# A change to a kernel

A Trainium2 kernel in raw Bass. Each change is traced through the code before it is run; then its result is given, and at the end why.

## The inputs

From the reference program:

~~~python
D_MODEL = 2048
BATCH = 1
SEQ = 512
DEPTH = 1
D_PLE = 256
RMS_EPS = 1e-6
POOL_WINDOWS = (2, 4, 8, 16)
N_POOL_GROUPS = 4
POOL_GROUP_DIM = 128
D_POOL = N_POOL_GROUPS * POOL_GROUP_DIM
N_HEADS = 12
QK_NOPE_DIM = 128
QK_ROPE_DIM = 64
QK_HEAD_DIM = QK_NOPE_DIM + QK_ROPE_DIM
V_HEAD_DIM = 128
Q_LORA_RANK = 512
KV_LORA_RANK = 512
D_ATTN = N_HEADS * V_HEAD_DIM
ROPE_THETA = 10000.0
Q_BLOCK = 128
D_MIX = D_POOL + D_ATTN
D_IN = D_POOL + Q_LORA_RANK + KV_LORA_RANK + QK_ROPE_DIM
PEER_HEADS = 8
PEER_N_KEYS = 128
PEER_N_EXPERTS = PEER_N_KEYS * PEER_N_KEYS
PEER_TOPK = 16
PEER_HALF_DIM = 128
PEER_QUERY_DIM = 2 * PEER_HALF_DIM
PEER_TOKEN_CHUNK = 128
PEER_V_SCALE = 0.5
kernel_name = "hymba_pool_mla_peer_block"
_drawn_inputs = setup_inputs
def setup_inputs(seed: int = 0) -> dict:
    key = jax.random.key(seed)
    ks = jax.random.split(key, 24)
    f32 = jnp.float32
    nrm = lambda k, shape, sc: jax.random.normal(k, shape, f32) * sc
    gain = lambda k, shape: 1.0 + 0.02 * jax.random.normal(k, shape, f32)
    L = DEPTH
    return {
        "x": jax.random.normal(ks[0], (BATCH, SEQ, D_MODEL), f32),
        "p": jax.random.normal(ks[1], (DEPTH, BATCH, SEQ, D_PLE), f32),
        "positions": jnp.broadcast_to(jnp.arange(SEQ, dtype=jnp.int32), (BATCH, SEQ)),
        "mix_norm_g": gain(ks[2], (L, D_MODEL)),
        "w_in": nrm(ks[3], (L, D_MODEL, D_IN), D_MODEL ** -0.5),
        "pool_w": nrm(ks[4], (L, N_POOL_GROUPS, POOL_GROUP_DIM, POOL_GROUP_DIM), POOL_GROUP_DIM ** -0.5),
        "pool_scale": gain(ks[5], (L, D_POOL)),
        "q_norm_g": gain(ks[6], (L, Q_LORA_RANK)),
        "w_uq": nrm(ks[7], (L, Q_LORA_RANK, N_HEADS * QK_HEAD_DIM), Q_LORA_RANK ** -0.5),
        "kv_norm_g": gain(ks[8], (L, KV_LORA_RANK)),
        "w_ukv": nrm(ks[9], (L, KV_LORA_RANK, N_HEADS * (QK_NOPE_DIM + V_HEAD_DIM)), KV_LORA_RANK ** -0.5),
        "w_o": nrm(ks[10], (L, D_MIX, D_MODEL), D_MIX ** -0.5),
        "ffn_norm_g": gain(ks[11], (L, D_MODEL)),
        "peer_wq": nrm(ks[12], (L, D_MODEL, PEER_HEADS * PEER_QUERY_DIM), D_MODEL ** -0.5),
        "peer_sub_keys": nrm(ks[13], (L, PEER_HEADS, 2, PEER_N_KEYS, PEER_HALF_DIM), PEER_HALF_DIM ** -0.5),
        "peer_u": nrm(ks[14], (L, PEER_N_EXPERTS, D_MODEL), D_MODEL ** -0.5),
        "peer_v": nrm(ks[15], (L, PEER_N_EXPERTS, D_MODEL), PEER_V_SCALE),
        "ple_norm_g": gain(ks[16], (L, D_MODEL)),
        "ple_w_gate": nrm(ks[17], (L, D_MODEL, D_MODEL), D_MODEL ** -0.5),
        "ple_w_proj": nrm(ks[18], (L, D_PLE, D_MODEL), D_PLE ** -0.5),
        "final_norm_g": gain(ks[19], (D_MODEL,)),
    }
def setup_inputs(seed=0):
    import zlib
    import numpy as np
    out = dict(_drawn_inputs(seed))
    spreads = {}
    factors = {'pool_scale': 18.488,
     'q_norm_g': 5.738,
     'kv_norm_g': 4.477,
     'ple_norm_g': 64.0,
     'final_norm_g': 8.472,
     'ffn_norm_g': 5.907}
    for name, (base, spread) in spreads.items():
        noise = np.random.default_rng([zlib.crc32(name.encode()), seed]).standard_normal(out[name].shape)
        drawn = base * np.exp(spread * noise) if base else spread * noise
        out[name] = __import__('jax').numpy.asarray(drawn.astype(out[name].dtype))
    for name, factor in factors.items():
        out[name] = (out[name] * factor).astype(out[name].dtype)
    return out
~~~

## The kernel

This version passes the check below. Parts that the changes do not touch are left out, as marked.

~~~python
from contextlib import ExitStack
import concourse.bass as bass
import numpy as np
from concourse import mybir
F32 = mybir.dt.float32
F32R = mybir.dt.float32r
BF16 = mybir.dt.bfloat16
U32 = mybir.dt.uint32
I32 = mybir.dt.int32
ALU = mybir.AluOpType
ACT = mybir.ActivationFunctionType
AX = mybir.AxisListType
P = 128
T = 512
D = 2048
DC = D // P
TC = T // P
EPS = 1e-6
HEADS = 12
LC = 512 // P
# ... lines 21 to 27 left out
TD = 384
TCD = TD // P
# ... lines 30 to 47 left out
U_PROJ = U_PEER + N_PEER
U_GATE = U_PROJ + 2
C_IDENT, C_IOTA, C_MASK, C_DUP = 0, 128, 256, 384
C_GAIN = 512
G_MIX, G_FFN, G_PLE, G_FIN, G_Q, G_KV, G_POOL = (C_GAIN + o for o in (0, 16, 32, 48, 64, 68, 72))
N_GAIN = 76
# ... lines 54 to 62 left out
G_MIX = ROWS // PER_G
def build_block(nc, x_t, p_t, positions, gains, consts, rope_cols, pool_inv, w_in, pool_w, w_head, w_v,
                w_o, w_q, keys, u_t, u_rows, v, w_proj, w_gate, out_t):
    ctx = ExitStack()
    with ctx:
# ... lines 68 to 81 left out
        x2_hi = at("x2_hi", two, [P, TC, DC, P], F32R)
        x2_lo = at("x2_lo", two + 32 * K, [P, TC, DC, P], F32R)
        ident = at("ident", rest, [P, P])
        iota = at("iota", rest + 512, [P, P])
        ones = at("ones", rest + K, [P, P])
        ident_b = at("ident_b", rest + K + 512, [P, P], BF16)
        mask_b = at("mask_b", rest + K + 768, [P, P], BF16)
        gain = at("gain", rest + 2 * K, [P, N_GAIN])
# ... lines 90 to 94 left out
        rinv = at("rinv", rest + 3 * K, [P, T])
        table = at("table", rest + 5 * K, [P, T])
        acc = table
        x_rows = at("x_rows", rest + 7 * K, [P, D])
# ... lines 99 to 113 left out
        l_hi = [at(f"l_hi{i}", two + 16 * K * i, [P, LC, T], F32R) for i in range(2)]
        l_lo = [at(f"l_lo{i}", two + 16 * K * i + 8 * K, [P, LC, T], F32R) for i in range(2)]
        sq_l = at("sq_l", two + 32 * K, [P, LC, T])
        rinv_l = at("rinv_l", two + 42 * K, [P, T])
# ... lines 118 to 162 left out
        row_acc = at("row_acc", one + 35 * K, [P, D])
        row = [at(f"row{i}", o, [P, D]) for i, o in enumerate((two + 24 * K, two + 56 * K, one + 43 * K, one + 51 * K))]
# ... lines 165 to 168 left out
        proj = at("proj", one, [P, DC, T])
        g_pre = at("g_pre", one + 56 * K, [P, T])
        g_sig = at("g_sig", one + 58 * K, [P, T])
        g_mul = at("g_mul", one + 60 * K, [P, T])
        bank = [ctx.enter_context(nc.psum_tensor(f"bank{i}", [P, T], F32)) for i in range(8)]
        def sem(name):
            return ctx.enter_context(nc.semaphore(name))
# ... lines 176 to 190 left out
        stat_sum, stat_var, stat_std, stat_inv = (sem(f"stat_{n}") for n in ("sum", "var", "std", "inv"))
# ... lines 192 to 223 left out
        acc_step = sem("acc_step")
# ... lines 225 to 245 left out
        e_scaled, e_gelu, e_gated, e_hi, e_ready = (
            sem(f"e_{n}") for n in ("scaled", "gelu", "gated", "hi", "ready"))
# ... lines 248 to 250 left out
        row_in = [sem(f"row_in{i}") for i in range(4)]
        row_done = sem("row_done")
        acc_zero = sem("acc_zero")
        dots_gelu, mix_ready = sem("dots_gelu"), sem("mix_ready")
        acc_turned, acc_added = sem("acc_turned"), sem("acc_added")
        p_in = sem("p_in")
        p_hi, p_ready = sem("p_hi"), sem("p_ready")
        x3_hi_ready, x3_ready, h3_sq = (sem(f"x3_{n}") for n in ("hi", "ready", "sq"))
# ... lines 259 to 264 stand in the diff
        ROPE_STEPS = 11
        ACC = DC + 1
        def a_slot(m, par):
            return m if m or not par else GROUP
        def head_block(j):
            return j if j < HEAD_HALF else j - HEAD_HALF + 8
        def chunk(tensor, n):
            if isinstance(n, int):
                return tensor[:, n, :]
            return tensor[:, bass.ds(n, 1), :].rearrange("p a t -> p (a t)")
        def tokens(ap):
            return ap.rearrange("p (t k) -> p t k", k=P)
# ... lines 277 to 290 left out
        def _(sp):
            def load_unit(u, halves, parts=(0, 1)):
                for s in parts:
                    if not isinstance(u, int) or u > 0:
                        sp.wait_ge(lo_ready, 2 * u - 1 + s)
                    dst, src = halves(s)
                    sp.dma_start(dst, src).then_inc(raw_loaded[s], 16)
# ... lines 298 to 303 left out
            sp.dma_start(gain[:, :], gains).then_inc(small_in, 16)
            for i in range(4):
                if i < 2:
                    load_unit(0, packed(w_in, 0), parts=(i,))
                sp.dma_start(h[:, 4 * i:4 * i + 4, :], x_t[:, 4 * i:4 * i + 4, :]).then_inc(x_in[i], 16)
            sp.dma_start(ident[:, :], consts[:, C_IDENT:C_IDENT + P]).then_inc(const_in, 16)
            sp.dma_start(iota[:, :], consts[:, C_IOTA:C_IOTA + P]).then_inc(const_in, 16)
            sp.dma_start(mask_f[:, :], consts[:, C_MASK:C_MASK + P]).then_inc(const_in, 16)
            sp.dma_start(dup[:, :], consts[:, C_DUP:C_DUP + P]).then_inc(const_in, 16)
            sp.dma_start(rope_c[:, :], rope_cols).then_inc(const_in, 16)
            sp.dma_start(p_inv[:, :, :], pool_inv).then_inc(const_in, 16)
            sp.dma_start(pool_wt[:, :, :], pool_w).then_inc(const_in, 16)
            sp.dma_start(pos_i[:, :], positions.to_broadcast([P, T])).then_inc(const_in, 16)
            with sp.Fori(1, N_IN) as n:
# ... lines 318 to 324 left out
            sp.wait_ge(pool_mixed, 4)
            for i in range(4):
                sp.dma_start(h[:, 4 * i:4 * i + 4, :], x_t[:, 4 * i:4 * i + 4, :]).then_inc(x_again, 16)
            sp.wait_ge(zeros_made, 1)
            for n in range(2, HEADS):
                load_unit(n + U_HEAD, head_w(n))
                if n - 2 < 2 * PUT_TB:
                    b, half = divmod(n - 2, 2)
                    sp.dma_start(g_dram[b, :, 64 * half:64 * half + 64, :],
                                 zeros[:, :].rearrange("p (i t) -> p i t", t=TB)).then_inc(zeros_stored, 16)
            with sp.Fori(0, DC) as n:
                load_unit(n + U_WO, packed(w_o, n))
            load_unit(U_WQ, packed(w_q, 0))
            sp.wait_ge(weights_used, U_WQ)
            sp.dma_start(k_all[:, :, :], keys).then_inc(keys_in, 16)
            load_unit(U_WQ + 1, packed(w_q, 1))
            with sp.Fori(1, PH) as i:
# ... lines 342 to 346 left out
            def store_block(b, s):
                sp.wait_ge(g_out, (TB // OH) * 2 * (b + 1))
                sp.dma_start(g_dram[b + PUT_TB], g_blk[s][:, :, :]).then_inc(g_stored[s], 16)
            with sp.Fori(0, ONE_TB // 2 - 2) as b2:
# ... lines 351 to 358 left out
            for s in range(2):
                sp.wait_ge(g_stored[s], 16 * (ONE_TB // 2))
            sp.wait_ge(gates_put, 16 * TOPK * PH)
            sp.wait_ge(spill_stored, 16 * N_GROUPS)
            def load_g(g, par):
                sp.dma_start(g_tile[par][:, :, :, :],
                             g_dram[:, :, bass.ds(g * GROUP, GROUP), :].rearrange("b j i t -> j b i t")
                             ).then_inc(g_in[par], 16)
                sp.dma_start(h_pre[par][:, :], h_dram[g]).then_inc(h_in[par], 16)
            def peer_group(g, par, first=False, last=False):
# ... lines 369 to 374 left out
                elif not last:
                    sp.wait_ge(e_gated, GROUP * g)
# ... lines 377 to 383 left out
            with sp.Fori(1, N_GROUPS // 2 - 1) as g2:
                peer_group(2 * g2, 0)
                peer_group(2 * g2 + 1, 1)
            peer_group(N_GROUPS - 2, 0)
            sp.wait_ge(row_done, 2 * ROWS)
            sp.dma_start(pt[:, :, :], p_t).then_inc(p_in, 16)
            peer_group(N_GROUPS - 1, 1, last=True)
            for n in range(2):
# ... lines 392 to 400 stand in the diff
            def passes(out, blk, slot, m_hi, m_lo, first, last):
                pe.matmul(out, w_hi[slot][:, blk, :], m_hi, start=first, stop=False)
                pe.matmul(out, w_hi[slot][:, blk, :], m_lo, start=False, stop=False)
                return pe.matmul(out, w_lo[slot][:, blk, :], m_hi, start=False, stop=last)
            def half_in(u, s):
                pe.wait_ge(lo_ready, 2 * u + 1 + s)
            def unit(u, slot, out, x_hi, x_lo, before=None, quarter_done=None):
                for b in range(16):
                    if b % 8 == 0:
                        half_in(u, b // 8)
                    if before:
                        before(b)
                    mm = passes(out, b, slot, x_hi(b), x_lo(b), b == 0, b == 15)
                    if b == 15:
                        mm.then_inc(weights_used, 1)
# ... lines 416 to 423 left out
            def unit_x1(u, slot, k, **more):
                unit(u, slot, bank[k][:, :], all_x1(x1_hi), all_x1(x1_lo), **more)
            def unit_x2(u, slot, k, **more):
                unit(u, slot, tokens(bank[k][:, :]), all_x2(x2_hi), all_x2(x2_lo), **more)
            def unit_dense(u, slot, k, **more):
                unit(u, slot, tokens(bank[k][:, 0:TD]), dense_x2(x2_hi), dense_x2(x2_lo), **more)
# ... lines 430 to 434 left out
            def x_sum(quarter):
                if quarter == 1:
                    pe.wait_ge(pool_step, DC - 1)
                    pe.matmul(bank[7][:, :], ones[:, :], x_acc[:, :], start=True, stop=True).then_inc(stat_sum, 1)
            unit_x1(1, 1, 1, quarter_done=x_sum)
            with pe.Fori(1, 3) as i:
                in_unit(2 * i, 0)
                in_unit(2 * i + 1, 1)
            def latent_sum(i):
                pe.wait_ge(lat_sq, i + 1)
                pe.wait_ge(stat_var, i + 1)
                for c in range(LC):
                    mm = pe.matmul(bank[7][:, :], ones[:, :], sq_l[:, c, :], start=(c == 0), stop=(c == LC - 1))
                mm.then_inc(stat_sum, 1)
            latent_sum(0)
            with pe.Fori(0, 2) as i:
# ... lines 451 to 458 left out
            def project(part, u, slot, out, lat):
                for c in range(LC):
                    blk = head_block(LC * part + c)
                    if blk % 8 == 0:
                        half_in(u, blk // 8)
                    mm = passes(out[:, :], blk, slot, l_hi[lat][:, c, :], l_lo[lat][:, c, :], c == 0, c == LC - 1)
                mm.then_inc((q_done, r_done, weights_used)[part], 1)
            def scores(hd):
                pe.wait_ge(act_proj, 2 * hd + 2)
                pe.wait_ge(dve_proj, hd + 1)
                for t in range(TC):
                    n = (t + 1) * P
                    ts = slice(t * P, n)
# ... lines 472 to 476 left out
            def turn_probs(hd, t):
# ... lines 478 to 483 left out
                for c in range(t + 1):
                    mm = pe.transpose(out[:, c * P:(c + 1) * P], prob[:, t * (t + 1) // 2 + c, :], ident[:, :])
                mm.then_inc(turned, 1)
            def mix_head(hd, par):
# ... lines 488 to 490 left out
                for c in range(TC):
                    mm = pe.matmul(bank[6][:, c * P:T], v_h[par][:, c, :], prob_t[:, c, c * P:T],
                                   start=(c == 0), stop=(c == TC - 1))
                mm.then_inc(mixed, 1)
# ... lines 495 to 508 left out
            pe.wait_ge(lat_ready, 2 * LC)
# ... lines 510 to 515 left out
            def values(n):
                slot = (U_V + n) % 2
                for t in range(TC):
                    ts = slice(t * P, (t + 1) * P)
# ... lines 520 to 524 left out
                    for c in range(LC):
                        if t == 0 and c % 2 == 0:
                            half_in(U_V + n, c // 2)
# ... lines 528 to 531 left out
                        mm = pe.matmul(out, l_lo[1][:, c, ts], hi_c, start=False, stop=(c == LC - 1))
                    mm.then_inc(v_made if t < TC - 1 else weights_used, 1)
# ... lines 534 to 545 left out
            with pe.Fori(0, (HEADS - 2) // 2) as i:
# ... lines 547 to 560 left out
            with pe.Fori(1, DC // 2) as i:
# ... lines 562 to 564 left out
            def key_scores(n, k):
                pe.wait_ge(q_ready, n + 1)
                for t in range(TC):
                    mm = pe.matmul(bank[2 + k][:, t * P:(t + 1) * P], q_f[k][:, t * P:(t + 1) * P],
                                   chunk(k_all, n), start=True, stop=True)
                mm.then_inc(s_done, 1)
            pe.wait_ge(x2_ready, DC)
            unit_x2(U_WQ, U_WQ % 2, 0)
            pe.wait_ge(acc_step, ACC)
            pe.matmul(bank[7][:, :], ones[:, :], acc[:, :], start=True, stop=True).then_inc(stat_sum, 1)
# ... lines 575 to 591 left out
            with pe.Fori(2, PH) as hd:
# ... lines 593 to 595 left out
            def sparse_rows(i):
                if i >= 2:
                    pe.wait_ge(rows_out, i - 1)
                for j in range(4):
                    out = bank[6 + i % 2][:, j * P:(j + 1) * P]
                    pe.matmul(out, x2_hi[:, TCD, 4 * i + j, :], ident_r[:, :], start=True, stop=False)
                    mm = pe.matmul(out, x2_lo[:, TCD, 4 * i + j, :], ident_r[:, :], start=False, stop=True)
                mm.then_inc(rows_made, 1)
# ... lines 604 to 611 left out
            pe.matmul(bank[2][:, 0:2], rinv[:, TD:T], ident[:, 0:2], start=True, stop=True).then_inc(col_made, 1)
# ... lines 613 to 617 left out
            for i in range(3):
                for t in range(1, TCD):
                    mm = pe.transpose(bank[i][:, t * P:(t + 1) * P],
                                      sel[i][:, t, :, :].rearrange("p h k -> p (h k)"), ident[:, :])
                mm.then_inc(hk_turned, 1)
            for e in range(6, ALONE):
                alone(e)
            def g_group(q, s, first=False):
                pe.wait_ge(oh_g, q + 1)
                for half in range(2):
# ... lines 628 to 630 left out
                    for t in range(4):
                        o = 4 * half + t
                        mm = pe.matmul(out[:, t * P:(t + 1) * P], one_ij[s][:, 1, o, :], one_g[s][:, o, :],
                                       start=True, stop=True)
                    mm.then_inc(g_done, 1)
# ... lines 636 to 640 left out
            def turn_acc(i):
                if i >= 2:
                    pe.wait_ge(acc_added, i - 1)
                for j in range(4):
                    c = 4 * i + j
                    mm = pe.transpose(bank[6 + i % 2][:, j * P:(j + 1) * P], row_acc[:, c * P:(c + 1) * P], ident[:, :])
                mm.then_inc(acc_turned, 1)
            g_block(0, 0)
            g_block(1, 1)
            with pe.Fori(1, ONE_TB // 2 - 1) as b2:
# ... lines 651 to 658 left out
            def second_product(g, par, q, u, slot, first=False):
                if q == 0:
                    pe.wait_ge(e_ready, GROUP * g + GROUP)
                half_in(u, 0)
                half_in(u, 1)
                for c in range(4):
                    if not (first and q == 0):
                        pe.wait_ge(v_added, 16 * g + 4 * q - 3 + c)
                    for m in range(GROUP):
                        a = a_slot(m, par)
                        mm = passes(bank[2 + c][:, 0:TD], 4 * m + c, slot, a_hi[a][:, :], a_lo[a][:, :],
                                    m == 0, m == GROUP - 1)
                    mm.then_inc(v_done if c < 3 else weights_used, 1)
# ... lines 672 to 685 left out
            with pe.Fori(1, N_GROUPS // 2 - 1) as g2:
# ... lines 687 to 691 left out
            for n in range(DC):
                u, b = U_PROJ + n // 8, n % 8 * 2
                if n % 4 == 0:
                    half_in(u, n // 4 % 2)
# ... lines 696 to 698 left out
                    pe.wait_ge(v_added, 16 * N_GROUPS - 5 + n)
                for c in range(2):
                    mm = passes(bank[n % 4][:, :], b + c, u % 2, pt_hi[:, c, :], pt_lo[:, c, :], c == 0, c == 1)
                mm.then_inc(weights_used if n % 8 == 7 else proj_done, 1)
            pe.wait_ge(x3_ready, DC)
            pe.wait_ge(act_proj_out, DC // 2)
            pe.wait_ge(dve_proj_out, DC // 2)
            unit_x2(U_GATE, U_GATE % 2, 0)
# ... lines 707 to 718 stand in the diff
                for s in halves:
                    act.wait_ge(raw_loaded[s], 16 * u + 16)
                    if s == 0 and not (isinstance(u, int) and u < 2):
                        act.wait_ge(weights_used, u - 1)
                    act.activation(w_hi[slot][:, 8 * s:8 * s + n, :], raw[s][:, 0:n, :], ACT.Copy)\
                       .then_inc(hi_ready, 1)
            def alone():
# ... lines 726 to 732 stand in the diff
                    hi(0, 0, halves=(i,))
                act.wait_ge(x_in[i], 16)
                for c in range(4 * i, 4 * i + 4):
                    act.activation(x1_hi[:, c, :], h[:, c, :], ACT.Copy, scale=gain[:, c:c + 1])\
                       .then_inc(x1_hi_ready, 1)
                if i == 3:
                    hi(1, 1)
                for c in range(4 * i, 4 * i + 4):
# ... lines 741 to 747 stand in the diff
            def latent_sq(i):
                act.wait_ge(in_out, 4 * i + 4)
                act.activation(sq_l[:, :, :], z[:, 4 * i:4 * i + 4, :], ACT.Square).then_inc(lat_sq, 1)
            def latent_hi(i):
                for c in range(LC):
                    act.wait_ge(lat_norm, 4 * i + c + 1)
# ... lines 754 to 767 stand in the diff
            act.activation(key_r[:, :], bank[6][:, :], ACT.Copy).then_inc(key_ready, 1)
            hi(U_HEAD0, U_HEAD0 % 2, n=HEAD_HALF)
            def head_q(hd):
                act.wait_ge(q_done, hd + 1)
                act.activation(q_n[:, :], bank[0][:, :], ACT.Copy, scale=SCALE).then_inc(act_proj, 1)
            def head_k(u):
                act.wait_ge(weights_used, u + 1)
# ... lines 775 to 791 left out
            def head(hd, slot, n=HEAD_HALF):
                u = hd + U_HEAD
                hi(u + 1, 1 - slot, n=n)
# ... lines 795 to 800 left out
            hi(U_V, U_V % 2)
            head_q(0)
            head_k(U_HEAD0)
            for n in range(1, N_V):
                hi(U_V + n, (U_V + n) % 2)
            for g in range(4):
                act.wait_ge(pool_mixed, g + 1)
                act.activation(x1_hi[:, g, :], bank[6 + g % 2][:, :], ACT.Copy,
                               scale=gain[:, G_POOL - C_GAIN + g:G_POOL - C_GAIN + g + 1]).then_inc(pool_hi, 1)
            hi(U_HEAD + 1, (U_HEAD + 1) % 2, n=HEAD_HALF)
            head_exp(0)
            with act.Fori(0, (HEADS - 2) // 2) as i:
# ... lines 813 to 818 left out
            def residual_out(n, k):
                hi(n + U_WO + 1, (U_WO + 1 + k) % 2)
                alone()
                act.wait_ge(h_ready, n + 1)
                act.activation(chunk2(x2_hi, n), tokens(chunk(h, n)), ACT.Copy,
                               scale=gain[:, bass.ds(n + G_FFN - C_GAIN, 1)])\
                   .then_inc(x2_hi_ready, 1)
                if not isinstance(n, int):
                    alone()
                    act.wait_ge(acc_step, n)
                act.activation(bank[2 + k][:, :], chunk(h, n), ACT.Square).then_inc(h_sq, 1)
            residual_out(0, 0)
            residual_out(1, 1)
            with act.Fori(1, DC // 2) as i:
# ... lines 833 to 839 left out
                act.wait_ge(gate_in, hd + 1)
                act.activation(b_exp[:, :, :], b_exp[:, :, :], ACT.Exp).then_inc(gate_exp, 1)
            def spill(n, k, u):
                if not isinstance(n, int) or n >= 1:
                    alone()
                    act.wait_ge(spill_stored, 16 * n)
                act.wait_ge(weights_used, u + 1)
                act.activation(h_out[:, :], bank[4 + k][:, 0:TD], ACT.Copy).then_inc(spill_out, 1)
# ... lines 848 to 854 stand in the diff
                u = 4 * i + U_WQ - 2
                hi(u + 1, (U_WQ + 1) % 2)
                score_out(2 * i - 1, 1)
                hi(u + 2, U_WQ % 2)
                spill(2 * i - 2, 0, u + 1)
                hi(u + 3, (U_WQ + 1) % 2)
                score_out(2 * i, 0)
                hi(u + 4, U_WQ % 2)
# ... lines 863 to 865 left out
            with act.Fori(2, PH) as i:
# ... lines 867 to 872 left out
            for e in range(ALONE):
                hi(U_ALONE + e + 1, (U_ALONE + e + 1) % 2)
# ... lines 875 to 894 left out
            def g_block(b, s, last=False):
                g_evict(b, s, 0)
                hi(b + U_BLOCK + 1, (U_BLOCK + 1 + s) % 2, halves=(0,))
                g_evict(b, s, 1)
                hi(b + U_BLOCK + 1, (U_BLOCK + 1 + s) % 2, halves=(1,))
# ... lines 900 to 905 left out
            with act.Fori(1, ONE_TB // 2 - 1) as b2:
# ... lines 907 to 921 left out
            def third_hi(c):
                act.wait_ge(v_added, 16 * (N_GROUPS - 1) + c + 1)
                act.wait_ge(acc_added, c // 4 + 1)
                act.activation(x2_hi[:, :, c, :], tokens(h[:, c, :]), ACT.Copy,
                               scale=gain[:, G_PLE - C_GAIN + c:G_PLE - C_GAIN + c + 1]).then_inc(x3_hi_ready, 1)
                if c >= 2:
                    act.wait_ge(acc_step, ACC + c)
                act.activation(sq_h[c % 2][:, :], h[:, c, :], ACT.Square).then_inc(h3_sq, 1)
            def peer_group(g, par, first=False, last=False):
                p = g * GROUP + 1
                if first:
                    hi(peer_unit(g, 1), peer_slot(1, par))
                    act.wait_ge(g_done, 2 * (TB // OH) * ONE_TB)
                    gelu(0)
                    hi(peer_unit(g, 2), peer_slot(2, par))
                    gated_hi(0, a_slot(0, par))
                    activate(p, a_slot(1, par))
                else:
                    hi(peer_unit(g, 1), peer_slot(1, par))
                    activate(p, a_slot(1, par))
                    hi(peer_unit(g, 2), peer_slot(2, par))
                activate(p + 1, a_slot(3, par))
                activate(p + 2, a_slot(2, par))
                if not last:
                    hi(peer_unit(g, 3), peer_slot(3, par))
                    activate(p + 3, a_slot(0, 1 - par))
                for q in range(4):
                    k = 4 + q - (1 if last else 0)
                    hi(peer_unit(g, k), peer_slot(k, par))
# ... lines 951 to 955 left out
            with act.Fori(1, G_DOT // 2) as g2:
# ... lines 957 to 960 left out
            with act.Fori(G_DOT // 2, N_GROUPS // 2 - 1) as g2:
# ... lines 962 to 965 left out
            for c in range(2):
                act.activation(pt_hi[:, c, :], pt[:, c, :], ACT.Copy).then_inc(p_hi, 1)
            peer_group(N_GROUPS - 1, 1, last=True)
            hi(U_PROJ + 1, (U_PROJ + 1) % 2)
            for n in range(0, DC, 2):
                if n == 8:
                    hi(U_GATE, U_GATE % 2)
# ... lines 973 to 979 stand in the diff
                act.wait_ge(gate_pre, n + 1)
                act.activation(g_sig[:, :], g_pre[:, :], ACT.Sigmoid).then_inc(gate_sig, 1)
                alone()
                act.wait_ge(h_end, n + 1)
                act.activation(bank[2 + k][:, :], chunk(h, n), ACT.Square).then_inc(end_sq, 1)
            act.wait_ge(gate_pre, 1)
# ... lines 986 to 996 stand in the diff
                for s in halves:
                    dve.wait_ge(hi_ready, 2 * u + s + 1)
# ... lines 999 to 1009 stand in the diff
                if c % 4 == 0 and c < 8:
                    lo(0, 0, halves=(c // 4,))
                dve.wait_ge(x1_hi_ready, c + 1)
                dve.scalar_tensor_tensor(x1_lo[:, c, :], h[:, c, :], gain[:, c:c + 1],
                                         x1_hi[:, c, :].bitcast(F32), ALU.mult, ALU.subtract).then_inc(x1_ready, 1)
            lo(1, 1)
            dve.wait_ge(const_in, 16 * 8)
            dve.tensor_copy(ident_b[:, :], ident[:, :]).then_inc(consts_done, 1)
# ... lines 1018 to 1029 left out
            rope_do(dve.tensor_copy(ang[:, :], pos_i[:, :]))
            rope_do(dve.tensor_scalar(ang[:, :], ang[:, :], rope_c[:, 0:1], None, ALU.mult))
            rope_do(dve.tensor_scalar(turn[:, :], ang[:, :], 1 / two_pi, magic, ALU.mult, ALU.add))
            rope_do(dve.tensor_scalar(turn[:, :], turn[:, :], -magic, None, ALU.add))
            for c in (c1, c2, c3):
                rope_do(dve.scalar_tensor_tensor(ang[:, :], turn[:, :], -c, ang[:, :], ALU.mult, ALU.add))
            rope_do(dve.tensor_scalar(ang[:, :], ang[:, :], rope_c[:, 1:2], None, ALU.add))
            rope_do(dve.tensor_scalar(turn[:, :], ang[:, :], float(np.float32(np.pi)), -two_pi, ALU.is_gt, ALU.mult))
# ... lines 1038 to 1049 stand in the diff
                                             rinv_l[:, :], ALU.mult, ALU.mult).then_inc(lat_norm, 1)
                for c in range(LC):
                    dve.wait_ge(lat_hi, 4 * i + c + 1)
                    dve.tensor_tensor(l_lo[i][:, c, :], z[:, 4 * i + c, :], l_hi[i][:, c, :].bitcast(F32),
                                      ALU.subtract).then_inc(lat_ready, 1)
            in_evict(0, 0)
            with dve.Fori(0, 2) as i:
                lo(2 * i + 2, 0)
# ... lines 1058 to 1063 left out
            with dve.Fori(0, 2) as i:
# ... lines 1065 to 1070 left out
            dve.tensor_tensor(key_p[:, :], z[:, 8, :], table[:, :], ALU.mult).then_inc(key_turned, 1)
# ... lines 1072 to 1078 left out
            def head_rv(hd):
                dve.wait_ge(r_done, hd + 1)
                dve.scalar_tensor_tensor(q_r[:, :], bank[1][:, :], SCALE, table[:, :], ALU.mult, ALU.mult)\
# ... lines 1082 to 1098 left out
            def head_softmax(hd):
# ... lines 1100 to 1104 left out
                dve.reciprocal(row_inv[:, :], row_sum[:, :]).then_inc(sum_inv, 1)
                dve.wait_ge(sum_inv, hd + 1)
                for t in range(TC):
                    a = t * (t + 1) // 2
                    pt_ = prob[:, a:a + t + 1, :]
                    dve.tensor_scalar(pt_, pt_, row_inv[:, t:t + 1], None, ALU.mult).then_inc(prob_ready, 1)
# ... lines 1111 to 1115 left out
            for g in range(4):
                dve.wait_ge(pool_hi, g + 1)
                dve.scalar_tensor_tensor(x1_lo[:, g, :], bank[6 + g % 2][:, :],
                                         gain[:, G_POOL - C_GAIN + g:G_POOL - C_GAIN + g + 1],
                                         x1_hi[:, g, :].bitcast(F32), ALU.mult, ALU.subtract).then_inc(y_ready, 1)
# ... lines 1121 to 1130 left out
            with dve.Fori(0, (HEADS - 2) // 2) as i:
# ... lines 1132 to 1137 left out
            def acc_clear():
                dve.memset(acc[:, :], 0.0).then_inc(acc_step, 1)
            def acc_add(a, n, b, squares):
                dve.wait_ge(squares, n + 1)
                dve.wait_ge(acc_step, ACC * a + n + 1)
                dve.tensor_tensor(acc[:, :], acc[:, :], bank[b][:, :], ALU.add).then_inc(acc_step, 1)
            acc_clear()
            dve.wait_ge(x_again, 64)
            with dve.Fori(0, DC // 2) as i:
                for k in range(2):
# ... lines 1148 to 1150 left out
                    dve.tensor_tensor(chunk(h, n), bank[k][:, :], chunk(h, n), ALU.add).then_inc(h_ready, 1)
                    dve.wait_ge(x2_hi_ready, n + 1)
                    dve.scalar_tensor_tensor(chunk2(x2_lo, n), tokens(chunk(h, n)),
                                             gain[:, bass.ds(n + G_FFN - C_GAIN, 1)],
                                             chunk2(x2_hi, n).bitcast(F32), ALU.mult, ALU.subtract)\
# ... lines 1156 to 1170 left out
            def query_out(n, k, u):
                dve.wait_ge(weights_used, u + 1)
                dve.tensor_tensor(q_f[k][:, :], bank[k][:, :], rinv[:, :], ALU.mult).then_inc(q_ready, 1)
# ... lines 1174 to 1192 left out
            def best_pairs(step):
                step(dve.tensor_tensor(cand[:, :, :, :],
                                       t_v[0][:, :, :].unsqueeze(3).to_broadcast([P, TC, TOPK, TOPK]),
                                       t_v[1][:, :, :].unsqueeze(2).to_broadcast([P, TC, TOPK, TOPK]), ALU.add),
                     max_next=True)
                top16(step, b_v, b_pos, cand[:, :, :, :].rearrange("p t a b -> p t (a b)"), cand_cut, TOPK * TOPK)
            def keys_and_gates(step, hd):
# ... lines 1200 to 1209 left out
                for p in range(2):
                    ins = dve.tensor_tensor(
                        picked[p][:, :, :].rearrange("p (t k) m -> p t k m", t=TC),
                        pick[p][:, :, :].rearrange("p (t k) m -> p t k m", t=TC),
                        t_if[p][:, :, :].unsqueeze(2).to_broadcast([P, TC, TOPK, TOPK]), ALU.mult)
                step(ins)
                dve.wait_ge(gate_exp, hd + 1)
                step(dve.tensor_reduce(b_sum[:, :], b_exp[:, :, :], AX.X, ALU.add))
                step(dve.reciprocal(b_inv[:, :], b_sum[:, :]))
# ... lines 1219 to 1226 left out
                for p in range(2):
                    dve.tensor_reduce(chosen(p), picked[p][:, :, :].rearrange("p (t k) m -> p t k m", t=TC),
                                      AX.X, ALU.add)
                dve.tensor_tensor(of_head(put_gate), b_exp[:, 0, :], b_inv[:, 0:1].to_broadcast([P, TOPK]), ALU.mult)
                step(dve.tensor_tensor(chosen(2), b_exp[:, :, :], b_inv[:, :].unsqueeze(2).to_broadcast([P, TC, TOPK]),
                                       ALU.mult))
                i_of, j_of = chosen(0), chosen(1)
                dve.scalar_tensor_tensor(of_head(expert), i_of[:, TCD, :], float(NK), j_of[:, TCD, :], ALU.mult, ALU.add)
                dve.scalar_tensor_tensor(pair_e[:, 0, :], j_of[:, 0, :], float(NK * TB),
                                         rope_c[:, 2:3].to_broadcast([P, TOPK]), ALU.mult, ALU.add)
# ... lines 1237 to 1243 stand in the diff
            with dve.Fori(1, PH) as i:
                u = 4 * i + U_WQ - 2
                step, k = step_by_step(PER_TOPK * (i - 1))
                lo(u + 1, (U_WQ + 1) % 2)
                half_topk(step, 2 * i - 2, 0)
                query_out(2 * i, 0, u)
                lo(u + 2, U_WQ % 2)
                half_topk(step, 2 * i - 1, 1)
# ... lines 1252 to 1272 left out
            def row_dot(k, b, loads):
                dve.wait_ge(row_in[b], 16 * loads)
                dve.scalar_tensor_tensor(row[b][:, :], row[b][:, :], 1.0, x_rows[:, :], ALU.mult, ALU.mult,
                                         accum_out=column(dots, k)).then_inc(row_done, 1)
            def row_mix(k, b, loads):
                dve.wait_ge(row_in[b], 16 * loads)
                dve.wait_ge(row_done, k + ROWS)
                dve.scalar_tensor_tensor(row_acc[:, :], row[b][:, :], column(mix, k), row_acc[:, :],
                                         ALU.mult, ALU.add).then_inc(row_done, 1)
# ... lines 1282 to 1288 left out
            def one_hots(q, s, first=False):
# ... lines 1290 to 1296 left out
                dve.tensor_tensor(one_g[s][:, :, :], one_ij[s][:, 0, :, :],
                                  hk_t[:, 2, bass.ds(OH * q + P, OH)].unsqueeze(2).to_broadcast([P, OH, NK]), ALU.mult)\
# ... lines 1299 to 1313 left out
            def scale(j, m, par, n, u=None, b=None):
# ... lines 1315 to 1320 left out
                dve.tensor_tensor(h_s[:, :], scores[:, 0:TD], rinv[:, 0:TD], ALU.mult).then_inc(e_scaled, 1)
            def gate(j, m, par, n):
                dve.wait_ge(e_gelu, j + 1)
                dve.wait_ge(g_in[par], 16 * n + 16)
                dve.tensor_tensor(h_a[:, :].rearrange("p (b t) -> p b t", t=TB),
                                  h_g[:, :].rearrange("p (b t) -> p b t", t=TB), g_tile[par][:, :, m, :], ALU.mult)\
# ... lines 1327 to 1334 left out
            def add_acc(i):
                dve.wait_ge(acc_turned, i + 1)
                hc = h[:, 4 * i:4 * i + 4, TD:T]
                dve.tensor_tensor(hc, tokens(bank[6 + i % 2][:, :]), hc, ALU.add).then_inc(acc_added, 1)
            def peer_group(g, g2, par, first=False, last=False, rows=lambda s: None, turn=False):
# ... lines 1340 to 1371 left out
                for q in range(4):
                    k = 3 + q - (1 if last else 0)
                    lo(peer_unit(g, k + 1), peer_slot(k + 1, par), halves=(0,))
                    for c in range(4):
# ... lines 1376 to 1380 left out
                        dve.tensor_tensor(hc, bank[2 + c][:, 0:TD], hc, ALU.add).then_inc(v_added, 1)
# ... lines 1382 to 1389 left out
            def third_lo(c):
                dve.wait_ge(x3_hi_ready, c + 1)
                dve.scalar_tensor_tensor(x2_lo[:, :, c, :], tokens(h[:, c, :]),
                                         gain[:, G_PLE - C_GAIN + c:G_PLE - C_GAIN + c + 1],
                                         x2_hi[:, :, c, :].bitcast(F32), ALU.mult, ALU.subtract).then_inc(x3_ready, 1)
# ... lines 1395 to 1403 left out
            with dve.Fori(1, G_DOT // 2) as g2:
# ... lines 1405 to 1408 left out
            dve.tensor_tensor(mix[:, :], mix[:, :], gate_rows[:, :], ALU.mult).then_inc(mix_ready, 1)
            dve.wait_ge(mix_ready, 1)
            with dve.Fori(G_DOT // 2, N_GROUPS // 2 - 1) as g2:
# ... lines 1412 to 1418 left out
            peer_group(N_GROUPS - 1, N_GROUPS // 2 - 1, 1, last=True)
            lo(U_PROJ + 1, (U_PROJ + 1) % 2)
            for n in range(1, DC, 2):
                if n == 9:
                    lo(U_GATE, U_GATE % 2)
                if n % 8 == 7:
                    dve.wait_ge(weights_used, U_PROJ + n // 8 + 1)
                else:
# ... lines 1427 to 1433 stand in the diff
                    lo(n + U_GATE + 1, (U_GATE + 1 + k) % 2)
                dve.wait_ge(weights_used, n + U_GATE + 1)
                dve.tensor_tensor(g_pre[:, :], bank[k][:, :], rinv[:, :], ALU.mult).then_inc(gate_pre, 1)
                dve.wait_ge(gate_sig, n + 1)
                dve.tensor_tensor(g_mul[:, :], g_sig[:, :], chunk(proj, n), ALU.mult).then_inc(gate_mul, 1)
                dve.wait_ge(gate_mul, n + 1)
# ... lines 1440 to 1454 stand in the diff
            for c in range(1, DC):
                pool.wait_ge(sq_ready, c + 1)
                if c > 1:
                    pool.wait_ge(pool_step, c - 1)
                pool.tensor_tensor(x_acc[:, :], sq_x[:, 0, :] if c == 1 else x_acc[:, :], sq_x[:, c, :], ALU.add)\
                    .then_inc(pool_step, 1)
            steps = [0]
            def win_do(ins):
# ... lines 1463 to 1465 left out
            for g, w in enumerate(WINDOWS):
# ... lines 1467 to 1470 left out
                for e in range(g + 1):
                    s = 2 ** e
                    win_do(pool.tensor_tensor(win[i][:, s:T], src[:, s:T], src[:, 0:T - s], ALU.add))
                    win_do(pool.tensor_copy(win[i][:, 0:s], src[:, 0:s]))
                    src, i = win[i][:, :], 1 - i
                win_do(pool.tensor_scalar(win[i][:, w:T], src[:, w:T], 1.0 / w, None, ALU.mult))
                win_do(pool.tensor_tensor(win[i][:, 0:w], src[:, 0:w], p_inv[:, g, 0:w], ALU.mult))
# ... lines 1478 to 1484 left out
            with pool.Fori(1, HEADS // 2) as i:
# ... lines 1486 to 1488 left out
            def put_gate_of(hd, k):
# ... lines 1490 to 1493 left out
                pool.indirect_dma_start(g_dram.rearrange("b j i t -> (b j i t)").unsqueeze(1),
                                        bass.IndirectOffsetOnAxis(ap=cell[:, hd, k:k + 1], axis=0),
                                        put_gate[:, hd, k:k + 1], None, compute_op=ALU.add)\
# ... lines 1497 to 1530 left out
            for c in range(DC):
                pool.wait_ge(h3_sq, c + 1)
                pool.wait_ge(acc_step, ACC + c + 1)
                pool.tensor_tensor(acc[:, :], acc[:, :], sq_h[c % 2][:, :], ALU.add).then_inc(acc_step, 1)
def _units(w, rows, cols):
    return np.ascontiguousarray(w.reshape(rows, P, cols, P).transpose(2, 1, 0, 3))
# ... lines 1537 to 1553 left out
def kernel(x, p, positions, mix_norm_g, w_in, pool_w, pool_scale, q_norm_g, w_uq, kv_norm_g, w_ukv, w_o,
# ... lines 1555 to 1561 left out
    uq = a(w_uq)[0].reshape(LC, P, HEADS, QK)
    ukv = a(w_ukv)[0].reshape(LC, P, HEADS, 2 * P)
    head = np.concatenate([uq[..., :P], uq[..., P:][..., turn], ukv[..., :P]], 0)
    arrays = {
# ... lines 1566 to 1576 left out
        "w_v": ukv[..., P:].reshape(LC, P, N_V, 4, P).transpose(2, 1, 0, 3, 4).reshape(N_V, P, 16, P),
# ... lines 1578 to 1590 left out
    out = nc.dram_tensor("out_t", (P, DC, T), F32, kind="ExternalOutput").ap()
    build_block(nc, **aps, out_t=out)
    got = run_bass_kernel_spmd(nc, [{f"in_{n}": v for n, v in arrays.items()}], core_ids=[0])
    return got.results[0]["out_t"].transpose(2, 1, 0).reshape(1, T, D)
~~~

## The check

Each version is built for the chip and then run in the instruction-level simulator with its race detector on. The run must end, and the outputs must be finite and agree with the reference within bounds. A version can fail by a data race, a semaphore race, a deadlock, NaN or inf, wrong values, a read of memory that it has not written, or a refusal by the build. The simulator fills memory that was never written with NaN and refuses most reads of bytes that still belong to an earlier tile.

## Change 1, to the kernel above

~~~diff
--- before.py
+++ after.py
@@ -259,6 +259,7 @@
         proj_done, act_proj_out, dve_proj_out = sem("proj_done"), sem("act_proj_out"), sem("dve_proj_out")
         gate_pre, gate_sig, gate_mul, h_end = (sem(f"gate_{n}") for n in ("pre", "sig", "mul", "end"))
         end_sq = sem("end_sq")
+        part_done = sem("part_done")
         fin_ready = sem("fin_ready")
         out_stored = sem("out_stored")
         PER_TOPK = 22
@@ -392,9 +393,11 @@
                 load_unit(U_PROJ + n, packed(w_proj, n))
             with sp.Fori(0, DC) as n:
                 load_unit(n + U_GATE, packed(w_gate, n))
-            for i in range(DC // 2):
-                sp.wait_ge(fin_ready, 2 * i + 2)
-                sp.dma_start(out_t[:, 2 * i:2 * i + 2, :], proj[:, 2 * i:2 * i + 2, :]).then_inc(out_stored, 16)
+            for part in range(2):
+                cols = slice(part * T // 2, (part + 1) * T // 2)
+                for i in range(DC // 4):
+                    sp.wait_ge(fin_ready, DC * part + 4 * i + 4)
+                    sp.dma_start(out_t[:, 4 * i:4 * i + 4, cols], proj[:, 4 * i:4 * i + 4, cols]).then_inc(out_stored, 16)
             sp.wait_ge(out_stored, 16 * (DC // 2))
         @block.tensor
         def _(pe):
@@ -707,12 +710,31 @@
             pe.wait_ge(acc_step, 2 * ACC)
             pe.matmul(bank[7][:, :], ones[:, :], acc[:, :], start=True, stop=True).then_inc(stat_sum, 1)
             unit_x2(U_GATE + 1, (U_GATE + 1) % 2, 1)
-            with pe.Fori(1, DC // 2) as i:
+            with pe.Fori(1, DC // 2 - 1) as i:
                 for k in range(2):
                     pe.wait_ge(gate_pre, 2 * i + k - 1)
                     unit_x2(2 * i + k + U_GATE, (U_GATE + k) % 2, k)
-            pe.wait_ge(acc_step, 3 * ACC)
-            pe.matmul(bank[7][:, :], ones[:, :], acc[:, :], start=True, stop=True).then_inc(stat_sum, 1)
+            def last_units(part, k):
+                u = U_GATE + DC - 2 + k
+                cols, pieces = slice(part * T // 2, (part + 1) * T // 2), slice(part * TC // 2, (part + 1) * TC // 2)
+                if part == 0:
+                    pe.wait_ge(gate_pre, DC - 3 + k)
+                for b in range(16):
+                    if part == 0 and b % 8 == 0:
+                        half_in(u, b // 8)
+                    mm = passes(tokens(bank[k + 4 * part][:, cols]), b, u % 2, x2_hi[:, pieces, b, :], x2_lo[:, pieces, b, :],
+                                b == 0, b == 15)
+                mm.then_inc(part_done, 1)
+            def end_sum(part):
+                cols = slice(part * T // 2, (part + 1) * T // 2)
+                pe.wait_ge(acc_step, 2 * ACC + DC - 1 + 2 + 2 * part)
+                pe.matmul(bank[7][:, cols], ones[:, :], acc[:, cols], start=True, stop=True).then_inc(stat_sum, 1)
+            last_units(0, 0)
+            last_units(0, 1)
+            last_units(1, 0)
+            end_sum(0)
+            last_units(1, 1)
+            end_sum(1)
         @block.scalar
         def _(act):
             def hi(u, slot, halves=(0, 1), n=8):
@@ -726,7 +748,7 @@
                 act.wait_ge(small_in, 16)
             def std(k, buf):
                 act.wait_ge(stat_var, k + 1)
-                act.activation(buf[:, :], buf[:, :], ACT.Sqrt).then_inc(stat_std, 1)
+                act.activation(buf, buf, ACT.Sqrt).then_inc(stat_std, 1)
             act.wait_ge(small_in, 16)
             for i in range(4):
                 if i < 2:
@@ -741,7 +763,7 @@
                     act.activation(sq_x[:, c, :], h[:, c, :], ACT.Square).then_inc(sq_ready, 1)
             act.wait_ge(rope_step, ROPE_STEPS)
             act.activation(table[:, :], ang[:, :], ACT.Sin).then_inc(rope_sin, 1)
-            std(0, rinv)
+            std(0, rinv[:, :])
             with act.Fori(0, 2) as i:
                 hi(2 * i + 2, 0)
                 hi(2 * i + 3, 1)
@@ -754,14 +776,14 @@
                     act.activation(l_hi[i][:, c, :], z[:, 4 * i + c, :], ACT.Copy).then_inc(lat_hi, 1)
             hi(6, 0)
             latent_sq(0)
-            std(1, rinv_l)
+            std(1, rinv_l[:, :])
             latent_hi(0)
             with act.Fori(0, 2) as i:
                 hi(2 * i + 7, 1)
                 hi(2 * i + 8, 0)
             latent_sq(1)
             hi(11, 1)
-            std(2, rinv_l)
+            std(2, rinv_l[:, :])
             latent_hi(1)
             hi(12, 0)
             act.wait_ge(key_sum, 1)
@@ -848,7 +870,7 @@
                 act.wait_ge(spill_out, n + 1)
                 act.dma_start(h_dram[n], h_out[:, :]).then_inc(spill_stored, 16)
             hi(U_WQ + 1, (U_WQ + 1) % 2)
-            std(3, rinv)
+            std(3, rinv[:, :])
             hi(U_WQ + 2, U_WQ % 2)
             score_out(0, 0)
             def choice(i):
@@ -973,7 +995,7 @@
                 act.wait_ge(proj_done, n + 1 - n // 8)
                 act.activation(proj[:, n, :], bank[n % 4][:, :], ACT.Copy).then_inc(act_proj_out, 1)
             hi(U_GATE + 1, (U_GATE + 1) % 2)
-            std(4, rinv)
+            std(4, rinv[:, :])
             def gate_out(n, k, more=True):
                 if more:
                     hi(n + U_GATE + 1, (U_GATE + 1 + k) % 2)
@@ -986,11 +1008,23 @@
             act.activation(g_sig[:, :], g_pre[:, :], ACT.Sigmoid).then_inc(gate_sig, 1)
             act.wait_ge(h_end, 1)
             act.activation(bank[2][:, :], h[:, 0, :], ACT.Square).then_inc(end_sq, 1)
-            with act.Fori(0, (DC - 2) // 2) as i:
+            with act.Fori(0, (DC - 4) // 2) as i:
                 gate_out(2 * i + 1, 1)
                 gate_out(2 * i + 2, 0)
-            gate_out(DC - 1, 1, more=False)
-            std(5, rinv)
+            gate_out(DC - 3, 1)
+            hi(U_GATE + DC - 1, (U_GATE + DC - 1) % 2)
+            def last_out(part, k):
+                n, cols = DC - 2 + 2 * part + k, slice(part * T // 2, (part + 1) * T // 2)
+                act.wait_ge(gate_pre, n + 1)
+                act.activation(g_sig[:, cols], g_pre[:, cols], ACT.Sigmoid).then_inc(gate_sig, 1)
+                act.wait_ge(h_end, n + 1)
+                act.activation(bank[2 + k][:, cols], h[:, DC - 2 + k, cols], ACT.Square).then_inc(end_sq, 1)
+            last_out(0, 0)
+            last_out(0, 1)
+            last_out(1, 0)
+            std(5, rinv[:, 0:T // 2])
+            last_out(1, 1)
+            std(6, rinv[:, T // 2:T])
         @block.vector
         def _(dve):
             def lo(u, slot, halves=(0, 1), n=8):
@@ -999,11 +1033,11 @@
                     dve.tensor_tensor(w_lo[slot][:, 8 * s:8 * s + n, :], raw[s][:, 0:n, :],
                                       w_hi[slot][:, 8 * s:8 * s + n, :].bitcast(F32), ALU.subtract)\
                        .then_inc(lo_ready, 1)
-            def inverse(k, buf, n):
+            def inverse(k, buf, n, cols=slice(0, T)):
                 dve.wait_ge(stat_sum, k + 1)
-                dve.tensor_scalar(buf[:, :], bank[7][:, :], 1.0 / n, EPS, ALU.mult, ALU.add).then_inc(stat_var, 1)
+                dve.tensor_scalar(buf, bank[7][:, cols], 1.0 / n, EPS, ALU.mult, ALU.add).then_inc(stat_var, 1)
                 dve.wait_ge(stat_std, k + 1)
-                dve.reciprocal(buf[:, :], buf[:, :]).then_inc(stat_inv, 1)
+                dve.reciprocal(buf, buf).then_inc(stat_inv, 1)
                 dve.wait_ge(stat_inv, k + 1)
             dve.memset(ones[:, :], 1.0).then_inc(consts_done, 1)
             for c in range(DC):
@@ -1038,12 +1072,12 @@
             rope_do(dve.tensor_tensor(ang[:, :], ang[:, :], turn[:, :], ALU.add))
             rope_do(dve.tensor_scalar(ang[:, :], ang[:, :], 3.1415925, -3.1415925, ALU.min, ALU.max))
             assert rope[0] == ROPE_STEPS
-            inverse(0, rinv, D)
+            inverse(0, rinv[:, :], D)
             def in_evict(u, slot):
                 dve.wait_ge(weights_used, u + 1)
                 dve.tensor_tensor(chunk(z, u), bank[slot][:, :], rinv[:, :], ALU.mult).then_inc(in_out, 1)
             def latent(i):
-                inverse(i + 1, rinv_l, LC * P)
+                inverse(i + 1, rinv_l[:, :], LC * P)
                 for c in range(LC):
                     zc = z[:, 4 * i + c, :]
                     dve.scalar_tensor_tensor(zc, zc, gain[:, G_Q - C_GAIN + 4 * i + c:G_Q - C_GAIN + 4 * i + c + 1],
@@ -1237,7 +1271,7 @@
                 step(dve.tensor_scalar(pair_e[:, 1, :], i_of[:, 0, :], float(TB), None, ALU.mult))
                 step(dve.tensor_tensor(of_head(cell), pair_e[:, 0, :], pair_e[:, 1, :], ALU.add))
             lo(U_WQ + 1, (U_WQ + 1) % 2)
-            inverse(3, rinv, D)
+            inverse(3, rinv[:, :], D)
             query_out(0, 0, U_WQ)
             lo(U_WQ + 2, U_WQ % 2)
             query_out(1, 1, U_WQ + 1)
@@ -1427,7 +1461,7 @@
                     dve.wait_ge(proj_done, n + 1 - n // 8)
                 dve.tensor_copy(proj[:, n, :], bank[n % 4][:, :]).then_inc(dve_proj_out, 1)
             lo(U_GATE + 1, (U_GATE + 1) % 2)
-            inverse(4, rinv, D)
+            inverse(4, rinv[:, :], D)
             acc_clear()
             def gate_out(n, k, more=True):
                 if more:
@@ -1440,15 +1474,35 @@
                 dve.tensor_tensor(chunk(h, n), chunk(h, n), g_mul[:, :], ALU.add).then_inc(h_end, 1)
                 acc_add(2, n, 2 + k, end_sq)
             gate_out(0, 0, more=False)
-            with dve.Fori(0, (DC - 2) // 2) as i:
+            with dve.Fori(0, (DC - 4) // 2) as i:
                 gate_out(2 * i + 1, 1)
                 gate_out(2 * i + 2, 0)
-            gate_out(DC - 1, 1, more=False)
-            inverse(5, rinv, D)
-            for c in range(DC):
-                dve.scalar_tensor_tensor(proj[:, c, :], h[:, c, :],
-                                         gain[:, G_FIN - C_GAIN + c:G_FIN - C_GAIN + c + 1], rinv[:, :],
-                                         ALU.mult, ALU.mult).then_inc(fin_ready, 1)
+            gate_out(DC - 3, 1)
+            lo(U_GATE + DC - 1, (U_GATE + DC - 1) % 2)
+            def last_out(part, k):
+                c, n, cols = DC - 2 + k, DC - 2 + 2 * part + k, slice(part * T // 2, (part + 1) * T // 2)
+                dve.wait_ge(part_done, 2 * part + k + 1)
+                dve.tensor_tensor(g_pre[:, cols], bank[k + 4 * part][:, cols], rinv[:, cols], ALU.mult).then_inc(gate_pre, 1)
+                dve.wait_ge(gate_sig, n + 1)
+                dve.tensor_tensor(g_mul[:, cols], g_sig[:, cols], proj[:, c, cols], ALU.mult).then_inc(gate_mul, 1)
+                dve.wait_ge(gate_mul, n + 1)
+                dve.tensor_tensor(h[:, c, cols], h[:, c, cols], g_mul[:, cols], ALU.add).then_inc(h_end, 1)
+                dve.wait_ge(end_sq, n + 1)
+                dve.wait_ge(acc_step, ACC * 2 + n + 1)
+                dve.tensor_tensor(acc[:, cols], acc[:, cols], bank[2 + k][:, cols], ALU.add).then_inc(acc_step, 1)
+            def final(part):
+                cols = slice(part * T // 2, (part + 1) * T // 2)
+                inverse(5 + part, rinv[:, cols], D, cols)
+                for c in range(DC):
+                    dve.scalar_tensor_tensor(proj[:, c, cols], h[:, c, cols],
+                                             gain[:, G_FIN - C_GAIN + c:G_FIN - C_GAIN + c + 1], rinv[:, cols],
+                                             ALU.mult, ALU.mult).then_inc(fin_ready, 1)
+            last_out(0, 0)
+            last_out(0, 1)
+            last_out(1, 0)
+            final(0)
+            last_out(1, 1)
+            final(1)
         @block.gpsimd
         def _(pool):
             pool.memset(zeros[:, :], 0.0).then_inc(zeros_made, 1)
~~~

### Trace

1. The diff, in order.
 - New semaphore `part_done`.
 - SP: eight output DMAs, now 4 chunks × 256 columns, waiting on `fin_ready`.
 - PE: the gate loop ends at i=6. `last_units` computes units 14 and 15 in column halves, in banks 0, 1, 4, 5. `end_sum` writes halves of bank 7.
 - ACT and DVE: `std` and `inverse` take access patterns instead of tensors.
 - ACT: `gate_out` runs to 13, `hi` of unit 15 stands alone, then four `last_out`, with `std(5)` and `std(6)`.
 - DVE: the same split, plus `final(part)` writing `proj` by halves.

2. Signatures. `std` is called for k = 0, 1, 2, 3, 4, and each call now passes `[:, :]`. `inverse` likewise has 0, `i + 1` for i = 0 and 1, 3 and 4 converted. The stat indices 0 to 4 are thus all accounted for, and 5 and 6 are new. `bank[7][:, cols]` with the default `slice(0, T)` is the old operand.

3. PE loop and weights. `pe.Fori(1, 7)` covers units 2 to 13. Each ends with `weights_used`, which reaches U_GATE+14 after unit 13. Does any wait need more, now that 14 and 15 only raise `part_done`? DVE `gate_out(n)` waits for n+U_GATE+1, at most U_GATE+14 for n=13. ACT `hi(U_GATE+15)` waits for u-1 = U_GATE+14. Both are met.

4. Weight preparation. `Fori(0, 6)` runs `gate_out` 1 to 12, and `gate_out(13, 1)` prepares unit 14 into slot (U_GATE+2)%2. `last_units(0,0)` reads u%2, the same slot. The explicit `hi`/`lo` for unit 15 use the other slot, whose last reader, unit 13, is done by step 3. SP's load of unit 15 waits for `lo_ready` 2u-1+s, which is unit 14's half s. The half-in waits of part 0 cover both halves of each unit. Part 1 reuses the same slots, and no `hi` of a unit 16 exists to overwrite them.

5. Output banks, part 0. Unit 14 waits `gate_pre` ≥ 13, so item 12 has been read out of bank 0. Unit 15 waits ≥ 14, so item 13 has been read out of bank 1. Part 1 writes banks 4 and 5 with no wait of its own: who read those last? The additions `bank[2 + c][:, 0:TD]` of the peer groups did, raising `v_added`. `third_hi(c)` waits up to `v_added` 16·N_GROUPS, `third_lo` follows it, and PE waited `x3_ready` ≥ DC before the gate units. Projections use `n % 4`, banks 0 to 3. Banks 4 and 5 are free.

6. Shapes. For part 1, cols = 256:512 and pieces = 2:4. `tokens` gives [P, 2, 128], and `x2_hi[:, 2:4, b, :]` is [P, 2, 128]. Each output stays within one bank. Each group has its own bank, so the start of one cannot clear the bits of another, which the Trainium skill's PSUM page makes the danger: `first_mm` clears the whole 2 KiB bank for the written quadrants.

7. `part_done`. PE raises it in the order (0,0), (0,1), (1,0), (1,1): 1, 2, 3, 4. DVE waits for 2·part+k+1: 1, 2, 3, 4. When DVE reads bank 0, PE is on 1 or later. When it reads 4, PE is on 7 or 5. No PE write shares the bank being read.

8. The ACT/DVE handshake, n = 14, 15, 16, 17. After `gate_out(13)`, `gate_pre`, `gate_sig`, `gate_mul`, `h_end` and `end_sq` all stand at 14. n=14 raises each to 15, and both engines wait for n+1 = 15. n=17 ends at 18.
 - `g_pre`: n=15 rewrites columns 0:256 after DVE waited `gate_sig` ≥ 15, so the sigmoid had finished reading.
 - `g_sig`: ACT writes for n=15 after `gate_pre` 16, which follows DVE's wait on `gate_mul` 15.
 - `g_mul`: the h addition of n-1 has finished, because DVE waited `end_sq`, which follows `h_end`.

9. Square banks. n=16 writes bank 2 columns 256:512; could DVE still read bank 2 for n=14? DVE's addition 15 waits `acc_step` ≥ 34+16 = 50, meaning addition 14 completed, and `h_end` 17 is raised only after that. n=17 in bank 3 has addition 16's wait, ≥ 51, covering addition 15. No conflict.

10. Accumulator count. ACC=17. The third clear makes 35, and additions 0 to 13 make 49. Addition n=14 waits for 34+15 = 49. After n=15 the count is 51. `end_sum(0)` waits for 34+15+2 = 51, so both first halves are in. n=16 and 17 make 52 and 53, and `end_sum(1)` waits for 53. While `end_sum(0)` reads `acc[:, 0:256]`, DVE may write `acc[:, 256:512]`: disjoint bytes.

11. Bank 7. `end_sum(1)` writes it again; has `inverse(5)` finished reading? DVE passes `stat_std` ≥ 6 only after ACT saw `stat_var` ≥ 6, raised by that read. Count 53 comes from a later DVE instruction. Ordered. `stat_sum` goes 6 then 7, matching k+1 for 5 and 6.

12. `rinv` is rewritten in place: does `last_out(1,1)` still need old values? It reads `rinv[:, 256:512]`, while `inverse(5)` writes only 0:256. `inverse(6)` writes the upper half after the last `g_pre`, whose completion DVE waited for through `gate_sig` 18. No stale or early value.

13. `final(0)` overwrites `proj[:, c, 0:256]` for all 16 chunks. Both part 0 `last_out` calls have consumed their proj columns, confirmed by `gate_mul` ≥ 16. `last_out(1,1)` reads `proj[:, 15, 256:512]`, untouched. `final(0)` reads `h[:, c, 0:256]`; the later h write is chunk 15, columns 256:512. `h_end` 16 was covered by `end_sq` 16, so h is complete there.

14. Output DMAs. Part 0 waits for `fin_ready` 4, 8, 12, 16; part 1 for 20, 24, 28, 32. DVE raises it 32 times, chunk by chunk, on a strict FIFO engine. DMA reads of one half meet DVE writes only in the other. Eight DMAs give 128 = 16·(DC//2). The in-flight DMAs share `out_stored`, but the only wait is for the full total, so the DMA page's warning about partial counts does not bite. Slices 4·i:4·i+4 over two halves cover 16 × 512.

15. Cycle check. PE: (0,0), (0,1), (1,0), sum 0, (1,1), sum 1. DVE and ACT: three `last_out`, stat 5, `last_out(1,1)`, stat 6. Sum 0 needs DVE's second `last_out`, which needs only `part_done` 2 and ACT. DVE's `final(0)` needs sum 0 and `std(5)`, and ACT reaches the latter after the third `last_out`. Unit (1,1) waits for nothing from `final(0)`. Every wait points backwards.

16. Legality. Added PSUM writes by ACT are fp32 at 1 KiB offsets, DVE instructions have at most one PSUM tensor input, and no SBUF is added. One more semaphore counts against the 256 on the core, of which some are reserved; the full total cannot be formed because declarations are left out.

17. Weighing. No fault was found. The riskiest new access is `final(0)` together with `inverse(5)` overwriting half of `proj` and `rinv` while unit 15's second half is pending. It closes on `rinv[:, cols]` and `proj[:, c, cols]` in `last_out`, which touch only the other half. Next comes the unguarded write of banks 4 and 5, closed by `pe.wait_ge(x3_ready, DC)`. The forecast is a pass, with the unseen semaphore total as a small remainder.

Verdict before the run: it passes the check (chance of passing: 94 in 100).

### Result

The version passed the check. It also gave the right result on a Trainium2 chip.

## Why change 1 passed

A near version failed with a data race:

~~~text
PsumBankConflict: PSUM bank conflict (core 0): PE WRITE(bank0) and the earlier DVE READ(bank0) both use PSUM bank 0, partitions 0-31, and nothing orders them: the earlier instruction is DVE instruction #3019 and engine PE is only synchronized with DVE instructions through #3018.
Prior Instruction I-12002 : DVE TensorTensor wait:S[part_done]>=1 out=[dt.float32@g_pre_175_set:[[512, 128], [1, 256]]] in=[dt.float32@bank0_set:[[512, 128], [1, 256]], dt.float32@rinv_72_set:[[512, 128], [1, 256]]] op=AluOpType.mult  update:S[gate_pre]++1
[cut]
~~~

From that version to this one:

~~~diff
--- before.py
+++ after.py
@@ -723,5 +723,5 @@
                     if part == 0 and b % 8 == 0:
                         half_in(u, b // 8)
-                    mm = passes(tokens(bank[k][:, cols]), b, u % 2, x2_hi[:, pieces, b, :], x2_lo[:, pieces, b, :],
+                    mm = passes(tokens(bank[k + 4 * part][:, cols]), b, u % 2, x2_hi[:, pieces, b, :], x2_lo[:, pieces, b, :],
                                 b == 0, b == 15)
                 mm.then_inc(part_done, 1)
@@ -1483,5 +1483,5 @@
                 c, n, cols = DC - 2 + k, DC - 2 + 2 * part + k, slice(part * T // 2, (part + 1) * T // 2)
                 dve.wait_ge(part_done, 2 * part + k + 1)
-                dve.tensor_tensor(g_pre[:, cols], bank[k][:, cols], rinv[:, cols], ALU.mult).then_inc(gate_pre, 1)
+                dve.tensor_tensor(g_pre[:, cols], bank[k + 4 * part][:, cols], rinv[:, cols], ALU.mult).then_inc(gate_pre, 1)
                 dve.wait_ge(gate_sig, n + 1)
                 dve.tensor_tensor(g_mul[:, cols], g_sig[:, cols], proj[:, c, cols], ALU.mult).then_inc(gate_mul, 1)
~~~

The easiest place to break is PE running ahead into part 1 while DVE still reads part 0. After `last_units(0, 0)` and `last_units(0, 1)`, `last_units(1, 0)` waits for nothing: its only `gate_pre` wait stands under `if part == 0`. Meanwhile DVE may still be reading `bank[0][:, 0:256]` for `g_pre`, started by `part_done` >= 1.

The near version used `bank[k]` for both parts. Its message names exactly that kind of pair: a PE write to bank 0 against DVE #3019, a read of `bank0` with wait `part_done>=1`, while PE was synchronized only through #3018. The PE instruction itself is cut; it is likely the first matmul of `last_units(1, 0)`. Different columns do not help: the PSUM page of the Trainium skill states that two engines collide on the same bank and 32-partition quadrant even at disjoint columns, and the message applies the bank rule.

Here `bank[k + 4 * part]` on both the writer and the reader puts part 1 in banks 4 and 5. While DVE reads bank 0 or 1, PE can only be in banks 1 or 4, since `end_sum(0)` first waits for both first-half additions, and bank 1 is read only after `part_done` 2. The old readers of banks 4 and 5, the additions from `bank[2 + c]`, are finished through `v_added`, the `third_hi`/`third_lo` chain and `pe.wait_ge(x3_ready, DC)`.

The trace in hindsight. The forecast was right. Step 7 decided it, naming the banks PE can be in while DVE reads bank 0 or bank 4, and step 5 closed the earlier use of banks 4 and 5. Step 6's "Each group has its own bank" holds for the four `last_units` groups only: the two `end_sum` groups share bank 7, which is harmless because each is a single matmul with nothing left to accumulate.

Step 14 is false in "DMA reads of one half meet DVE writes only in the other": the DMA started at `fin_ready` 4 reads chunks 0 to 3 of columns 0:256 while DVE may write chunks 4 to 15 of those same columns. The bytes are still disjoint, by chunk.

The result settles the semaphore total left open in step 16. The part of step 5 that rests on the `v_added` chain uses printed lines, though the readers of banks 4 and 5 in the left-out lines were not seen.

To carry over. When a change splits a matmul output into column halves so that PE can start the second half while another engine reads the first, check that the halves lie in different PSUM banks or that a wait orders them, because disjoint columns of one bank and quadrant still collide.
